# Reordering of tensor work in the RG-LRU tile loop, with later store waits at the HGRN start and a shifted branch load/split schedule

A Trainium2 kernel in raw Bass, reviewed for correctness before it was run.

## The reference

~~~python
import jax, jax.numpy as jnp
from jax import lax
import numpy as np
D_MODEL = 1024
BATCH = 1
SEQ = 1024
DEPTH = 1
D_MIX = D_MODEL
N_BRANCH = 3
LRU_HEADS = 4
LRU_BLOCK = D_MIX // LRU_HEADS
LRU_CONV_WIDTH = 4
LRU_C = 8.0
HGRN_HEADS = 8
HGRN_DK = D_MIX // HGRN_HEADS
HGRN_DV = D_MIX // HGRN_HEADS
HGRN_CHUNK = 64
GATE_CLIP = 30.0
CONF_WIDTH = 31
MEM_LEN = 256
XA_HEADS = 4
XA_HEAD_DIM = D_MODEL // XA_HEADS
D_FF = 4 * D_MODEL
EPS = 1e-6
IN_SPLIT_SIZES = (D_MIX, D_MIX,
                  D_MIX, D_MIX, D_MIX, D_MIX,
                  D_MIX, D_MIX,
                  N_BRANCH * D_MODEL)
N_IN = sum(IN_SPLIT_SIZES)
kernel_name = "hybrid_rglru_hgrn2_conformer_block"
def rmsnorm(x, g):
    xf = x.astype(jnp.float32)
    y = xf * lax.rsqrt(jnp.mean(xf * xf, axis=-1, keepdims=True) + EPS)
    return (y * g.astype(jnp.float32)).astype(x.dtype)
def layernorm(x, g, b):
    xf = x.astype(jnp.float32)
    mu = jnp.mean(xf, axis=-1, keepdims=True)
    xc = xf - mu
    var = jnp.mean(xc * xc, axis=-1, keepdims=True)
    y = xc * lax.rsqrt(var + EPS) * g.astype(jnp.float32) + b.astype(jnp.float32)
    return y.astype(x.dtype)
def causal_dw_conv(x, w, b):
    k, c = w.shape
    y = lax.conv_general_dilated(
        x, w[:, None, :].astype(x.dtype), window_strides=(1,),
        padding=((k - 1, 0),), dimension_numbers=("NWC", "WIO", "NWC"),
        feature_group_count=c)
    return y + b.astype(x.dtype)
def _lin_combine(left, right):
    a_l, b_l = left
    a_r, b_r = right
    return a_l * a_r, a_r * b_l + b_r
def rglru_branch(xb, yb, conv_w, conv_b, wx, bx, wa, ba, lam):
    bsz, s, _ = xb.shape
    xc = causal_dw_conv(xb, conv_w, conv_b)
    xh = xc.reshape(bsz, s, LRU_HEADS, LRU_BLOCK)
    gate_x = jax.nn.sigmoid(jnp.einsum("bshi,hij->bshj", xh, wx).reshape(bsz, s, D_MIX) + bx)
    gate_a = jax.nn.sigmoid(jnp.einsum("bshi,hij->bshj", xh, wa).reshape(bsz, s, D_MIX) + ba)
    log_a = -LRU_C * gate_a.astype(jnp.float32) * jax.nn.softplus(-lam.astype(jnp.float32))
    log_a = jnp.minimum(log_a, -1e-6)
    a = jnp.exp(log_a)
    mult = jnp.sqrt(-jnp.expm1(2.0 * log_a))
    u = xc.astype(jnp.float32) * gate_x.astype(jnp.float32) * mult
    _, h = lax.associative_scan(_lin_combine, (a, u), axis=1)
    return h.astype(xb.dtype) * jax.nn.gelu(yb)
def hgrn2_branch(q, f, i, g, lb, norm_g):
    bsz, s, _ = q.shape
    dtype = q.dtype
    n_chunks = s // HGRN_CHUNK
    lb = lb.astype(jnp.float32)
    qf = jax.nn.silu(q.astype(jnp.float32)) * (HGRN_DK ** -0.5)
    z = jnp.clip(f.astype(jnp.float32), -GATE_CLIP, GATE_CLIP)
    logf = jax.nn.log_sigmoid(z) + jnp.log1p(lb * jnp.exp(-z))
    logf = jnp.minimum(logf, 0.0)
    kf = -jnp.expm1(logf)
    vf = i.astype(jnp.float32)
    def to_chunks(t):
        return t.reshape(bsz, n_chunks, HGRN_CHUNK, HGRN_HEADS, -1).transpose(1, 0, 3, 2, 4)
    causal = jnp.tril(jnp.ones((HGRN_CHUNK, HGRN_CHUNK), dtype=bool))[:, :, None]
    def step(state, inp):
        qc, kc, vc, gc = inp
        bcum = jnp.cumsum(gc, axis=2)
        o_inter = jnp.einsum("bhcd,bhde->bhce", qc * jnp.exp(bcum), state)
        diff = bcum[:, :, :, None, :] - bcum[:, :, None, :, :]
        decay = jnp.where(causal, jnp.exp(jnp.where(causal, diff, 0.0)), 0.0)
        attn = jnp.einsum("bhid,bhijd,bhjd->bhij", qc, decay, kc)
        o = o_inter + jnp.einsum("bhij,bhje->bhie", attn, vc)
        b_last = bcum[:, :, -1:, :]
        state = (jnp.exp(b_last[:, :, 0, :])[..., None] * state
                 + jnp.einsum("bhcd,bhce->bhde", kc * jnp.exp(b_last - bcum), vc))
        return state, o
    s0 = jnp.zeros((bsz, HGRN_HEADS, HGRN_DK, HGRN_DV), jnp.float32)
    _, o = lax.scan(step, s0, (to_chunks(qf), to_chunks(kf), to_chunks(vf), to_chunks(logf)))
    o = o.transpose(1, 0, 3, 2, 4).reshape(bsz, s, HGRN_HEADS, HGRN_DV)
    gg = jax.nn.silu(g.astype(jnp.float32)).reshape(bsz, s, HGRN_HEADS, HGRN_DV)
    o = rmsnorm(o, norm_g) * gg
    return o.reshape(bsz, s, D_MIX).astype(dtype)
def conformer_conv_branch(va, vg, dw_w, dw_b, ln_g, ln_b):
    u = va * jax.nn.sigmoid(vg)
    u = causal_dw_conv(u, dw_w, dw_b)
    u = layernorm(u, ln_g, ln_b)
    return jax.nn.silu(u)
def cross_attention(h, mem_n, wq, wkv, wo):
    bsz, s, _ = h.shape
    m = mem_n.shape[1]
    q = (h @ wq).reshape(bsz, s, XA_HEADS, XA_HEAD_DIM)
    k, v = jnp.split(mem_n @ wkv, 2, axis=-1)
    k = k.reshape(bsz, m, XA_HEADS, XA_HEAD_DIM)
    v = v.reshape(bsz, m, XA_HEADS, XA_HEAD_DIM)
    sc = jnp.einsum("bshd,bmhd->bhsm", q, k).astype(jnp.float32) * (XA_HEAD_DIM ** -0.5)
    p = jax.nn.softmax(sc, axis=-1).astype(h.dtype)
    o = jnp.einsum("bhsm,bmhd->bshd", p, v).reshape(bsz, s, D_MODEL)
    return o @ wo
def setup_inputs(seed: int = 0) -> dict:
    key = jax.random.key(seed)
    ks = iter(jax.random.split(key, 40))
    L = DEPTH
    def nrm(shape, scale):
        return jax.random.normal(next(ks), shape, jnp.float32) * scale
    def gain(shape):
        return 1.0 + nrm(shape, 0.02)
    x = nrm((BATCH, SEQ, D_MODEL), 1.0)
    mem = nrm((BATCH, MEM_LEN, D_MODEL), 1.0)
    hgrn_lower_bounds = nrm((L, D_MIX), 1.0)
    norm_pre_mix = gain((L, D_MODEL))
    norm_post_mix = gain((L, D_MODEL))
    w_in = nrm((L, D_MODEL, N_IN), D_MODEL ** -0.5)
    lru_conv_w = nrm((L, LRU_CONV_WIDTH, D_MIX), LRU_CONV_WIDTH ** -0.5)
    lru_conv_b = nrm((L, D_MIX), 0.01)
    lru_wx = nrm((L, LRU_HEADS, LRU_BLOCK, LRU_BLOCK), LRU_BLOCK ** -0.5)
    lru_bx = nrm((L, D_MIX), 0.01)
    lru_wa = nrm((L, LRU_HEADS, LRU_BLOCK, LRU_BLOCK), LRU_BLOCK ** -0.5)
    lru_ba = nrm((L, D_MIX), 0.01)
    u = jax.random.uniform(next(ks), (L, D_MIX), jnp.float32, 0.9, 0.999)
    a0 = u ** (1.0 / LRU_C)
    lru_lambda = jnp.log(a0) - jnp.log1p(-a0)
    hgrn_norm_g = gain((L, HGRN_DV))
    conf_dw_w = nrm((L, CONF_WIDTH, D_MIX), CONF_WIDTH ** -0.5)
    conf_dw_b = nrm((L, D_MIX), 0.01)
    conf_ln_g = gain((L, D_MIX))
    conf_ln_b = nrm((L, D_MIX), 0.01)
    w_branch = nrm((L, N_BRANCH, D_MIX, D_MODEL), D_MIX ** -0.5)
    w_mix_out = nrm((L, D_MODEL, D_MODEL), D_MODEL ** -0.5)
    norm_pre_xa = gain((L, D_MODEL))
    norm_post_xa = gain((L, D_MODEL))
    mem_norm_g = gain((L, D_MODEL))
    xa_wq = nrm((L, D_MODEL, D_MODEL), D_MODEL ** -0.5)
    xa_wkv = nrm((L, D_MODEL, 2 * D_MODEL), D_MODEL ** -0.5)
    xa_wo = nrm((L, D_MODEL, D_MODEL), D_MODEL ** -0.5)
    norm_pre_mlp = gain((L, D_MODEL))
    norm_post_mlp = gain((L, D_MODEL))
    mlp_w1 = nrm((L, D_MODEL, D_FF), D_MODEL ** -0.5)
    mlp_w2 = nrm((L, D_FF, D_MODEL), D_FF ** -0.5)
    return {"x": x, "mem": mem, "hgrn_lower_bounds": hgrn_lower_bounds,
            "norm_pre_mix": norm_pre_mix, "norm_post_mix": norm_post_mix, "w_in": w_in,
            "lru_conv_w": lru_conv_w, "lru_conv_b": lru_conv_b, "lru_wx": lru_wx,
            "lru_bx": lru_bx, "lru_wa": lru_wa, "lru_ba": lru_ba, "lru_lambda": lru_lambda,
            "hgrn_norm_g": hgrn_norm_g, "conf_dw_w": conf_dw_w, "conf_dw_b": conf_dw_b,
            "conf_ln_g": conf_ln_g, "conf_ln_b": conf_ln_b, "w_branch": w_branch,
            "w_mix_out": w_mix_out, "norm_pre_xa": norm_pre_xa, "norm_post_xa": norm_post_xa,
            "mem_norm_g": mem_norm_g, "xa_wq": xa_wq, "xa_wkv": xa_wkv, "xa_wo": xa_wo,
            "norm_pre_mlp": norm_pre_mlp, "norm_post_mlp": norm_post_mlp,
            "mlp_w1": mlp_w1, "mlp_w2": mlp_w2}
def reference(x, mem, hgrn_lower_bounds, norm_pre_mix, norm_post_mix, w_in,
              lru_conv_w, lru_conv_b, lru_wx, lru_bx, lru_wa, lru_ba, lru_lambda,
              hgrn_norm_g, conf_dw_w, conf_dw_b, conf_ln_g, conf_ln_b, w_branch,
              w_mix_out, norm_pre_xa, norm_post_xa, mem_norm_g, xa_wq, xa_wkv, xa_wo,
              norm_pre_mlp, norm_post_mlp, mlp_w1, mlp_w2):
    bsz, s, _ = x.shape
    lb_soft = jax.nn.softmax(hgrn_lower_bounds.astype(jnp.float32), axis=0)
    lb_all = jnp.cumsum(lb_soft, axis=0) - lb_soft[0]
    split_idx = list(np.cumsum(IN_SPLIT_SIZES)[:-1])
    for l in range(DEPTH):
        h = rmsnorm(x, norm_pre_mix[l])
        z = h @ w_in[l]
        lru_x, lru_y, hq, hf, hi, hg, ca, cg, gate_logits = jnp.split(z, split_idx, axis=-1)
        y_lru = rglru_branch(lru_x, lru_y, lru_conv_w[l], lru_conv_b[l], lru_wx[l], lru_bx[l],
                             lru_wa[l], lru_ba[l], lru_lambda[l])
        y_hgrn = hgrn2_branch(hq, hf, hi, hg, lb_all[l], hgrn_norm_g[l])
        y_conf = conformer_conv_branch(ca, cg, conf_dw_w[l], conf_dw_b[l], conf_ln_g[l], conf_ln_b[l])
        branches = jnp.stack([y_lru, y_hgrn, y_conf], axis=2)
        proj = jnp.einsum("bsnw,nwd->bsnd", branches, w_branch[l])
        gates = jax.nn.sigmoid(gate_logits.reshape(bsz, s, N_BRANCH, D_MODEL))
        mixed = jnp.sum(gates * proj, axis=2) @ w_mix_out[l]
        x = x + rmsnorm(mixed, norm_post_mix[l])
        h = rmsnorm(x, norm_pre_xa[l])
        mem_n = rmsnorm(mem, mem_norm_g[l])
        xa = cross_attention(h, mem_n, xa_wq[l], xa_wkv[l], xa_wo[l])
        x = x + rmsnorm(xa, norm_post_xa[l])
        h = rmsnorm(x, norm_pre_mlp[l])
        ff = jnp.square(jax.nn.relu(h @ mlp_w1[l])) @ mlp_w2[l]
        x = x + rmsnorm(ff, norm_post_mlp[l])
    return x
_drawn_inputs = setup_inputs
def setup_inputs(seed=0):
    import zlib
    import numpy as np
    out = dict(_drawn_inputs(seed))
    spreads = {}
    factors = {'norm_pre_mix': 2.94,
     'norm_post_mix': 3.87,
     'lru_bx': 24.672,
     'lru_ba': 32.12,
     'hgrn_norm_g': 5.748,
     'conf_dw_b': 6.065,
     'conf_ln_g': 15.961,
     'conf_ln_b': 30.1,
     'norm_pre_xa': 4.797,
     'norm_post_xa': 15.448,
     'mem_norm_g': 3.139,
     'norm_pre_mlp': 46.393,
     'norm_post_mlp': 97.627}
    for name, (base, spread) in spreads.items():
        noise = np.random.default_rng([zlib.crc32(name.encode()), seed]).standard_normal(out[name].shape)
        drawn = base * np.exp(spread * noise) if base else spread * noise
        out[name] = __import__('jax').numpy.asarray(drawn.astype(out[name].dtype))
    for name, factor in factors.items():
        out[name] = (out[name] * factor).astype(out[name].dtype)
    return out
~~~

## The kernel before

This version passed the check below.

Parts that the change does not touch are left out, as marked.

~~~python
from contextlib import ExitStack
import concourse.bass as bass
from concourse import mybir
F32 = mybir.dt.float32
F32R = mybir.dt.float32r
U8 = mybir.dt.uint8
ACT = mybir.ActivationFunctionType
ALU = mybir.AluOpType
AX_X = mybir.AxisListType.X
P = 128
D = 1024
T = 1024
M = 256
KB = D // P
HALF = T // 2
CHUNK = 128
NCH = T // CHUNK
LEVELS = 7
CW, LW = 31, 4
FFB = 4
EPS = 1e-6
CLIP = 30.0
LRU_C = 8.0
DK_SCALE = float(P) ** -0.5
XA_HEADS = 4
XA_SCALE = float(D // XA_HEADS) ** -0.5
MT = M // P
ST = HALF // P
(G_PRE_MIX, G_POST_MIX, G_PRE_XA, G_POST_XA, G_PRE_MLP, G_POST_MLP, G_MEM, HLB, LRU_B, LRU_BX,
 LRU_BA, LRU_LAM, HG_G, CONF_B, CONF_G, CONF_LB) = range(16)
LRU_W = 16
CONF_W = LRU_W + LW
NP = CONF_W + CW
NEG = 10
NEG_GAINS = (G_MEM, G_PRE_MIX, G_PRE_XA, G_PRE_MLP)
N_KV = 0
N_CONF = N_KV + 2 * KB
N_LRU = N_CONF + 2 * KB
N_HG = N_LRU + 2 * KB
N_GATE = N_HG + 4 * KB
N_BR = N_GATE + 3 * KB
N_MIX = N_BR + 2 * 3 * KB
N_Q = N_MIX + 2 * KB
N_WO = N_Q + 2 * KB
N_MLP = N_WO + 2 * KB
N_END = N_MLP + 2 * 2 * FFB * KB
W_BR = N_BR
W_MIX = W_BR + 3 * KB
W_Q = W_MIX + KB
W_WO = W_Q + KB
W_MLP = W_WO + KB
W_END = W_MLP + 2 * FFB * KB
BR_ORDER = ((0, 0), (1, 0), (0, 1), (1, 1), (2, 0), (2, 1))
def sums_to(q):
    return 2 * sum(BR_ORDER[i // 4][0] > 0 for i in range(q + 1))
MLP_ORDER = [("up", 0), ("up", 1), ("down", 0), ("up", 2), ("down", 1), ("up", 3), ("down", 2), ("down", 3)]
# ... lines 57 to 78 left out
def build(nc, xT, memT, wall, lru_gates, params, masks, ident_in, out):
    with ExitStack() as ctx:
        def sem(name):
            return ctx.enter_context(nc.semaphore(name))
# ... lines 83 to 87 left out
        ROW = T * 4
        HROW = HALF * 4
# ... lines 90 to 95 left out
        WGT = 1472 + 4 * KB * NP + 512 + 64
# ... lines 97 to 100 left out
        KV_SLOT = (0, 2, 1, 3)
        M0 = N_CONF // 2
        HT = WGT + 6 * ROW
# ... lines 104 to 106 left out
        CONV = HT + 16 * ROW
        PAD = CW - 1
        UB = (T + PAD + 2) * 4
# ... lines 110 to 115 left out
        ARENA = CONV + 2 * UB + 7 * ROW
# ... lines 117 to 137 left out
        LXB = (T + 2 * LW) * 4
        lxb = [at(f"lxb{p}", ARENA + p * LXB, [P, T + LW - 1]) for p in range(2)]
        L = ARENA + 2 * LXB
# ... lines 141 to 152 left out
        TOP = L + 17 * ROW
# ... lines 154 to 180 left out
        ps = [ctx.enter_context(nc.psum_tensor(f"ps{u}", [P, T], F32)) for u in range(2)]
        xa = ctx.enter_context(nc.psum_tensor("xa", [P, T], F32))
        xb = ctx.enter_context(nc.psum_tensor("xb", [P, T], F32))
# ... lines 184 to 190 left out
        def dram(name, shape, dt=F32):
            return nc.dram_tensor(name, shape, dt, kind="Internal").ap()
# ... lines 193 to 215 left out
        w_high = sem("w_high")
        mm_done = sem("mm_done")
        evac = sems("evac")
        dve_step, act_step = sem("dve_step"), sem("act_step")
# ... lines 220 to 228 left out
        lmm_done, lgate_done, la_ready, ldec_done, lm_ready, lmult_done, ylru_ready = (
            sem(s) for s in ("lmm_done", "lgate_done", "la_ready", "ldec_done", "lm_ready", "lmult_done", "ylru_ready"))
        ylru_stored = sem("ylru_stored")
        hsig, hsigq, hsigg, diag_done, lv_ready, lv_done, lv_free = (
            sem(s) for s in ("hsig", "hsigq", "hsigg", "diag_done", "lv_ready", "lv_done", "lv_free"))
# ... lines 234 to 257 left out
        def _(pe):
            def mm3(out, wh, wl, xh, xl, start, stop):
                nc.tensor.matmul(out, wh, xh, start=start, stop=False)
                nc.tensor.matmul(out, wh, xl, start=False, stop=False)
                return nc.tensor.matmul(out, wl, xh, start=False, stop=stop)
            def take(m, u):
                pe.wait_ge(w_split, 2 * (m - M0) + u + 1)
                pe.wait_ge(evac[u], m)
            def product(u, out, hi, lo, cols=slice(None)):
                for k in range(KB):
                    mm = mm3(out, w_hi[:, u, k], w_lo[:, u, k], hi[:, k, cols], lo[:, k, cols], k == 0, k == KB - 1)
                return mm
            def half_of(u, n):
                cols = slice(n * HALF, (n + 1) * HALF)
                return product(u, ps[u][:, cols], h_hi, h_lo, cols)
            def full_tile(m, u):
                take(m, u)
                half_of(u, 0)
                half_of(u, 1).then_inc(mm_done, 1)
            def half_pair(m, r, hi, lo):
                for u in range(2):
                    pe.wait_ge(w_split, 2 * (m - M0) + u + 1)
                    pe.wait_ge(evac[u], max(m - 1, N_BR // 2) if type(m) is int else m - 1)
                    product(u, half_bank(u, r), hi, lo).then_inc(mm_done, 1)
            def half_tiles(m0, hi, lo):
                with pe.Fori(m0 // 2, m0 // 2 + 2) as i:
                    for r in range(2):
                        half_pair(2 * i + r, r, hi, lo)
            def keys_tile(n):
# ... lines 287 to 290 left out
                for k in range(KB):
                    if n == 0 and k % 4 == 0:
                        pe.wait_ge(mem_scaled, k // 4 + 1)
                    mm = nc.tensor.matmul(key_bank(n), w_kv[:, slot, k], mem_g[:, k], start=k == 0, stop=k == KB - 1)
                mm.then_inc(mm_done, 1)
            def values_tile(n):
                slot, group, pair = KV_SLOT[n % 4], (n - KB) // 4, n % 4
                pe.wait_ge(kvw_loaded[slot], 16 * (n // 4 + 1))
                for mt in range(MT):
                    if n == KB:
                        pe.wait_ge(evac[mt], KB // 2)
                    for k in range(2):
                        mm = nc.tensor.matmul(ps[mt][:, group * HALF:(group + 1) * HALF],
                                              mem_g[:, 2 * pair + k, mt * P:(mt + 1) * P],
                                              w_kv[:, slot, 4 * k:4 * k + 4].rearrange("p a n -> p (a n)"),
                                              start=pair == 0 and k == 0, stop=pair == 3 and k == 1)
                mm.then_inc(mm_done, 1)
            keys_tile(0)
            pe.wait_ge(mem_acc_done, 1)
            nc.tensor.matmul(xa[:, 0:M], ones[:], m_acc[:], start=True, stop=True).then_inc(mem_stat, 1)
            for n in range(1, KB):
                keys_tile(n)
            pe.wait_ge(xacc_done, KB)
            for n in range(2):
                cols = slice(n * HALF, (n + 1) * HALF)
                mm = nc.tensor.matmul(xb[:, cols], ones[:], x_acc[:, cols], start=True, stop=True)
            mm.then_inc(x_stat, 1)
            for n in range(KB, 2 * KB):
                values_tile(n)
            pe.wait_ge(h_split, KB)
            with pe.Fori(N_CONF // 2, N_LRU // 2) as m:
                full_tile(m, 0)
                full_tile(m, 1)
            with pe.Fori(0, KB // 2) as b:
                m = N_LRU // 2 + 2 * b
                for q in range(4):
                    full_tile(m + q // 2, q % 2)
                pe.wait_ge(lg_split, b + 1)
                pe.wait_ge(lru_split, 2 * b + 2)
                for p in range(2):
                    for g, acc in enumerate((xa, xb)):
                        if p:
                            pe.wait_ge(lgate_done, 4 * b + g + 1)
                        for n in range(2):
                            cols = slice(n * HALF, (n + 1) * HALF)
                            for k in range(2):
                                w = slice(p * P, (p + 1) * P)
                                mm = mm3(acc[:, cols], lg_hi[:, g, k, w], lg_lo[:, g, k, w],
                                         lxc_hi[:, k, cols], lxc_lo[:, k, cols], k == 0, k == 1)
                        mm.then_inc(lmm_done, 1)
            def per_chunk(n, product):
                for c in range(n):
                    mm = product(c, slice(c * CHUNK, (c + 1) * CHUNK))
                return mm
            def level(h, l):
                pe.wait_ge(lv_ready, LEVELS * h + l)
                pe.wait_ge(lv_free, (LEVELS + 1) * h + max(l - 1, 1))
                keys = hg["k"] if l == 1 else hg[f"kp{l % 2}"]
                for c in range(NCH):
                    w = CHUNK // 2
                    at0 = (l % 2) * HALF + c * w
                    mm = nc.tensor.matmul(xb[:, at0:at0 + w], keys[:, c * CHUNK:(c + 1) * CHUNK],
                                          hqp[l % 2][:, c * w:(c + 1) * w], start=True, stop=True)
                mm.then_inc(lv_done, 1)
            def keys_turn(h):
                pe.wait_ge(kr_ready, h)
                pe.wait_ge(vtok_done, h)
                per_chunk(NCH - 1, lambda c, ch: nc.tensor.transpose(xa[:, ch], hg["kr"][:, ch], ident[:])).then_inc(ktr_done, 1)
            def chunk_states(h):
                pe.wait_ge(krt_done, h)
                per_chunk(NCH - 1, lambda c, ch: nc.tensor.matmul(
                    xa[:, ch], hg["krt"][:, ch], hg["vtok"][:, ch], start=True, stop=True)).then_inc(ds_done, 1)
            def head_output(h):
                pe.wait_ge(lv_free, (LEVELS + 1) * h)
                pe.wait_ge(state_ready, h)
                def product(c, ch):
                    mm = nc.tensor.matmul(xb[:, ch], hg["vtok"][:, ch], hg["attn"][:, ch], start=True, stop=c == 0)
                    if c:
                        before = slice((c - 1) * CHUNK, c * CHUNK)
                        mm = nc.tensor.matmul(xb[:, ch], hg["state"][:, before], hg["qpf"][:, ch], start=False, stop=True)
                    return mm
                per_chunk(NCH, product).then_inc(out_done, 1)
# ... lines 373 to 378 left out
            def tiles_beside_tail(m, h):
                take(m, 0)
                half_of(0, 0)
                level(h - 1, LEVELS)
                keys_turn(h)
                half_of(0, 1).then_inc(mm_done, 1)
                chunk_states(h)
                take(m, 1)
                half_of(1, 0)
                head_output(h)
                half_of(1, 1).then_inc(mm_done, 1)
                head_stat(h)
            for h in runs(pe, KB):
# ... lines 392 to 395 left out
                else:
                    tiles_beside_tail(m, h)
                take(m + 1, 0)
                half_of(0, 0)
                pe.wait_ge(evac[1], m + 1)
                if not first(h):
                    pe.wait_ge(oc_done, h)
                per_chunk(NCH, lambda c, ch: nc.tensor.matmul(
                    xb[:, ch], hg["k"][:, ch], hg["q"][:, ch], start=True, stop=True)).then_inc(diag_done, 1)
                half_of(0, 1).then_inc(mm_done, 1)
                level(h, 1)
                level(h, 2)
                level(h, 3)
                take(m + 1, 1)
                half_of(1, 0)
                level(h, 4)
                half_of(1, 1).then_inc(mm_done, 1)
                level(h, 5)
                level(h, 6)
# ... lines 415 to 530 left out
        def _(dve):
# ... lines 532 to 596 left out
            def keys_scaled(n):
                dve.wait_ge(mm_done, n + 1)
                if n >= 2:
                    dve.wait_ge(kv_hi_done, n - 1)
# ... lines 601 to 729 left out
            def sides(t, c):
                both = t[:].rearrange("p (n two c) -> p n two c", two=2, c=c)
                return both[:, :, 0], both[:, :, 1]
            def all_blocks(x, c):
                return x.to_broadcast([P, HALF // c, c])
            zc, sp_, sn, f, b, k, q, gg = (hg[x] for x in ("zc", "sp", "sn", "f", "b", "k", "q", "gg"))
            def queries(h, l, last):
                c = 2 ** (l - 1)
                s.wait(last)
                if l > 1:
                    mul(sides(hg[f"kp{l % 2}"], c)[0], sides(k, c)[0], sides(b, c)[0])
                mul(hqp[l % 2][:].rearrange("p (n c) -> p n c", c=c), sides(q, c)[1], sides(f, c)[1]).then_inc(lv_ready, 1)
            def widen(h, l):
                c = 2 ** (l - 1)
                bl, _ = sides(b, c)
                fl, fr = sides(f, c)
                dve.wait_ge(lv_ready, LEVELS * h + l)
                if l == 1:
                    done(v.tensor_copy(bl, fr))
                else:
                    done(mul(bl, bl, all_blocks(fr[:, :, c - 1:c], c)))
                return s.at(mul(fr, fr, all_blocks(fl[:, :, c - 1:c], c)))
            def scores_out(h, l):
                c = 2 ** (l - 1)
                dve.wait_ge(lv_done, LEVELS * h + l)
                v.memset(small[:, 14:15], 0.0)
                chunks = hg["attn"][:].rearrange("p (ch n two c) -> p ch n two c", ch=NCH, two=2, c=c)
                mask = lvmask[:, l - 1].rearrange("p (o n c) -> p o n c", o=1, c=c).to_broadcast([P, NCH, CHUNK // 2 // c, c])
                bank = xb[:, (l % 2) * HALF:(l % 2 + 1) * HALF].rearrange("p (ch n c) -> p ch n c", ch=NCH, c=c)
                v.copy_predicated(chunks[:, :, :, 1], mask, bank).then_inc(lv_free, 1)
            def states(h):
                dve.wait_ge(ds_done, h)
                done(v.tensor_copy(hg["state"][:, 0:CHUNK], xa[:, 0:CHUNK]))
                for c in range(1, NCH - 1):
                    ch = slice(c * CHUNK, (c + 1) * CHUNK)
                    ins = v.scalar_tensor_tensor(hg["state"][:, ch], hg["state"][:, (c - 1) * CHUNK:c * CHUNK],
                                                 f[:, (c + 1) * CHUNK - 1:(c + 1) * CHUNK], xa[:, ch], ALU.mult, ALU.add)
                    if c < NCH - 2:
                        done(ins)
                ins.then_inc(state_ready, 1)
            def gated_output(h, m):
                dve.wait_ge(evac[1], m)
                dve.wait_ge(oc_done, h)
                return s.at(v.scalar_tensor_tensor(gg[:], gg[:], -1.0, hg["oc"][:], ALU.mult, ALU.mult))
            def normed_output(h, gated):
                dve.wait_ge(hrt_done, h)
                done(newton(hg["rt"][:], hg["nw"][:], xa[:], 1.0 / P))
                s.wait(gated)
                mul(gg[:], gg[:], hg["rt"][:]).then_inc(hy_ready, 1)
            def head(h):
                m = N_HG // 2 + 2 * h
                if not first(h):
                    scores_out(h - 1, LEVELS)
                dve.wait_ge(mm_done, 2 * m + 1)
                v.tensor_scalar(zc[:], ps[0][:], CLIP, -CLIP, ALU.min, ALU.max).then_inc(evac[0], 1)
                if not first(h):
                    states(h)
                    dve.wait_ge(state_ready, h)
                lb, lb1 = (der[:, i, bass.ds(h, 1)] for i in (0, 1))
                dve.wait_ge(hsig, 2 * h + 2)
                done(v.scalar_tensor_tensor(f[:], sn[:], lb, sp_[:], ALU.mult, ALU.add))
                s.at(v.tensor_scalar(f[:], f[:], 1.0, None, ALU.min))
                s.at(v.tensor_scalar(k[:], sn[:], lb1, 0.0, ALU.mult, ALU.max))
                last = s.at(v.memset(sides(b, 1)[1], 1.0))
                if not first(h):
                    gated = gated_output(h, m)
                dve.wait_ge(hsigq, h + 1)
                v.scalar_tensor_tensor(q[:], ps[1][:], DK_SCALE, hg["qs"][:], ALU.mult, ALU.mult).then_inc(evac[1], 1)
                dve.wait_ge(evac[1], m + 1)
                queries(h, 1, last)
                last = widen(h, 1)
                queries(h, 2, last)
                if not first(h):
                    normed_output(h, gated)
                dve.wait_ge(diag_done, h + 1)
                v.tensor_tensor(hg["attn"][:].rearrange("p (n c) -> p n c", c=CHUNK), xb[:].rearrange("p (n c) -> p n c", c=CHUNK),
                                ident[:].rearrange("p (o c) -> p o c", o=1).to_broadcast([P, NCH, CHUNK]), ALU.mult).then_inc(lv_free, 1)
                dve.wait_ge(lv_free, (LEVELS + 1) * h + 1)
                scores_out(h, 1)
                for l in range(2, LEVELS):
                    last = widen(h, l)
                    queries(h, l + 1, last)
                    if l == 5:
                        dve.wait_ge(hsigg, h + 1)
                        dve.wait_ge(hy_free, h + 1)
                        v.scalar_tensor_tensor(gg[:], ps[1][:], pc(h, HG_G), sp_[:], ALU.mult, ALU.mult).then_inc(evac[1], 1)
                    scores_out(h, l)
                s.wait(widen(h, LEVELS))
                mul(hg["kr"][:], k[:], b[:]).then_inc(kr_ready, 1)
                s.at(mul(hg["qpf"][:], q[:], f[:]))
            dve.wait_ge(ylru_ready, KB)
            dve.wait_ge(ylru_stored, 16 * KB // 2)
            for t in ("b", "kp0", "kp1"):
                done(v.memset(hg[t][:], 1.0))
            head(0)
            s.loop(28, start=1)
            with dve.Fori(1, KB) as h:
                s.body(h)
                head(h)
            s.end(KB)
            scores_out(KB - 1, LEVELS)
            states(KB)
            normed_output(KB, gated_output(KB, N_GATE // 2))
            def centred(p):
                idx, j = divmod(p, 4)
                h = BR_ORDER[idx][1]
                cols = slice(h * HALF, (h + 1) * HALF)
                dve.wait_ge(cdev_ready, KB)
                dve.wait_ge(y_split, p - 1)
                for u in range(2):
                    mul(yst[p % 2][:, u], cdev[:, 2 * j + u, cols], crs[:, cols]).then_inc(y_pre, 1)
            def split_branch(p):
                idx, j = divmod(p, 4)
                dve.wait_ge(y_hi_done, p + 1)
                low(yb_lo[idx % 2][:, 2 * j:2 * j + 2], yst[p % 2][:], yb_hi[idx % 2][:, 2 * j:2 * j + 2]).then_inc(y_split, 1)
            v.memset(ub[0][:, 0:PAD], 0.0)
            done(v.memset(crs[:], 0.0))
            for i in range(KB // 2):
                dve.wait_ge(glu_loaded[i % 2], 16 * (i // 2) + 16)
                cout_free(i + KB // 2, True)
                last = conv_taps(ub[1 - i % 2], 2 * i + 1, range(CW), s.base + s.k)
                conv_end(i + KB // 2, True, last)
                split_branch(i)
            def mixed_low(q):
                h, j = BR_ORDER[q // 4][1], q % 4
                for u in range(2):
                    t = 2 * j + u
                    dve.wait_ge(mg_hi_done, KB * h + t + 1)
                    low(hx_lo[h][:, t], macc[h][:, t], hx_hi[h][:, t]).then_inc(mg_split, 1)
            def deviations(j):
                dve.wait_ge(cdev_loaded[j], 16)
                for u in range(2):
                    t = 2 * j + u
                    sub(cdev[:, t], cmu[:], cdev[:, t]).then_inc(cdev_ready, 1)
            def variance(j):
                for u, buf in enumerate((cout, gbuf)):
                    dve.wait_ge(cdev_sq, 2 * j + u + 1)
                    if j or u:
                        dve.wait_ge(cvar_ready, 2 * j + u)
                    add(crs[:], crs[:], buf[:]).then_inc(cvar_ready, 1)
            for q in range(24):
                idx, j = divmod(q, 4)
                br, h = BR_ORDER[idx]
                m = N_BR // 2 + q
                slot = gst[q % 2]
                if q < 20:
                    if BR_ORDER[idx + 1][0] == 2:
                        centred(q + 4)
                    split_branch(q + 4)
                dve.wait_ge(g_loaded[q % 2], 16 * (q // 2) + 16)
                for u in range(2):
                    dve.wait_ge(mm_done, 2 * m + u + 1)
                    out_ = slot[:, u] if br else macc[h][:, 2 * j + u]
                    mul(out_, half_bank(u, q % 2), slot[:, u]).then_inc(evac[u], 1)
# ... lines 884 to 1035 left out
            def down_out(m, h, j, r):
                for u in range(2):
                    t = bass.ds(2 * j + u, 1)
                    dve.wait_ge(mm_done, 2 * m + u + 1)
                    add(xx[h][:, t], xx[h][:, t], half_bank(u, r)).then_inc(evac[u], 1)
            for h in range(2):
# ... lines 1042 to 1072 left out
        def _(act):
# ... lines 1074 to 1097 left out
            def values_high(group):
                act.wait_ge(mem_normed, 1)
                act.wait_ge(mm_done, KB + 4 * (group + 1))
                for mt in range(MT):
                    cols = slice(group * HALF, (group + 1) * HALF)
# ... lines 1103 to 1116 left out
            with act.Fori(0, KB) as c:
                m = N_CONF // 2 + c
                act.wait_ge(evac[0], m)
                act.wait_ge(mm_done, 2 * m + 2)
                a.activation(sigb[:], ps[1][:], ACT.Sigmoid).then_inc(evac[1], 1)
            s.loop(2)
            for b in runs(act, KB // 2):
                s.body(b)
                m = N_LRU // 2 + 2 * b
                for p in range(2):
                    act.wait_ge(mm_done, 2 * m + p + 1)
                    copy(lxb[p][:, LW - 1:], ps[p][:]).then_inc(evac[p], 1)
                if not first(b):
                    act.wait_ge(ylru_ready, 2 * b)
                for p in range(2):
                    act.wait_ge(xc_ready, 2 * b + p + 1)
                    copy(lxc_hi[:, p], lxc[:, p]).then_inc(xc_hi_done, 1)
                if not first(b):
                    act.wait_ge(ylru_stored, 16 * b)
                for p in range(2):
                    act.wait_ge(mm_done, 2 * m + p + 3)
                    a.activation(lgel[:, p], ps[p][:], ACT.Gelu_apprx_tanh).then_inc(evac[p], 1)
                for p in range(2):
                    for g, (out_, acc, bias) in enumerate(((lgx, xa, LRU_BX), (lga, xb, LRU_BA))):
                        act.wait_ge(lmm_done, 4 * b + 2 * p + g + 1)
                        a.activation(out_[:, p], acc[:], ACT.Sigmoid, bias=pc(2 * b + p, bias)).then_inc(lgate_done, 1)
                for p in range(2):
                    act.wait_ge(la_ready, 2 * b + p + 1)
                    a.activation(ltanh[:, p], lga[:, p], ACT.Tanh, scale=-1.0)
                    done(a.activation(ldec[:, p], lga[:, p], ACT.Exp))
                    a.activation(lsq[:, p], ldec[:, p], ACT.Square).then_inc(ldec_done, 1)
                for p in range(2):
                    act.wait_ge(lm_ready, 2 * b + p + 1)
                    a.activation(lsq[:, p], ltanh[:, p], ACT.Sqrt).then_inc(lmult_done, 1)
            s.end(KB // 2)
            def state_keys(h):
                act.wait_ge(ktr_done, h)
                last = (NCH - 1) * CHUNK
                copy(hg["krt"][:, 0:last], xa[:, 0:last]).then_inc(krt_done, 1)
            def output(h):
                act.wait_ge(out_done, h)
                a.activation(hg["osq"][:], xb[:], ACT.Square).then_inc(osq_done, 1)
                copy(hg["oc"][:], xb[:]).then_inc(oc_done, 1)
            def output_norm(h):
                act.wait_ge(hstat_done, h)
                rsqrt(hg["rt"][:], hg["nw"][:], xa[:], 1.0 / P).then_inc(hrt_done, 1)
            def head(h):
                m = N_HG // 2 + 2 * h
                if not first(h):
                    state_keys(h)
                act.wait_ge(evac[0], m + 1)
                for out_, sign in ((hg["sp"], 1.0), (hg["sn"], -1.0)):
                    a.activation(out_[:], hg["zc"][:], ACT.Sigmoid, scale=sign).then_inc(hsig, 1)
                if not first(h):
                    output(h)
                act.wait_ge(mm_done, 2 * m + 2)
                a.activation(hg["qs"][:], ps[1][:], ACT.Sigmoid).then_inc(hsigq, 1)
                if not first(h):
                    output_norm(h)
                act.wait_ge(mm_done, 2 * m + 3)
                copy(hg["vt"][:], ps[0][:]).then_inc(evac[0], 1)
                act.wait_ge(lv_ready, LEVELS * h + 1)
                act.wait_ge(mm_done, 2 * m + 4)
                a.activation(hg["sp"][:], ps[1][:], ACT.Sigmoid).then_inc(hsigg, 1)
                act.wait_ge(vtr_done, h + 1)
                copy(hg["vtok"][:], xa[:]).then_inc(vtok_done, 1)
            act.wait_ge(glu_stored, 16 * KB // 2)
            act.wait_ge(conv_stored, 16 * KB // 2)
            head(0)
            s.loop(1, start=1)
            with act.Fori(1, KB) as h:
                s.body(h)
# ... lines 1189 to 1203 left out
            for i in range(4):
                for r in range(3):
                    for u, buf in enumerate((sigb, gbuf)):
                        m = N_GATE // 2 + 3 * i + r
                        if r or not first(i):
                            act.wait_ge(gate_stored[u], 48 * i + 16 * r)
                        act.wait_ge(mm_done, 2 * m + u + 1)
                        a.activation(buf[:], ps[u][:], ACT.Sigmoid).then_inc(evac[u], 1)
                        if first(i) and r == 0:
# ... lines 1213 to 1221 left out
            for q in range(24):
                idx, j = divmod(q, 4)
                if idx and j == 0:
                    act.wait_ge(mm_done, N_BR + KB * idx)
                if q < 20:
                    branch_high(q + 4)
# ... lines 1228 to 1244 left out
            def squares(turn, h, j):
# ... lines 1246 to 1248 left out
                for u in range(2):
                    act.wait_ge(mm_done, 2 * m + u + 1)
                    act.wait_ge(evac[u], m)
                    a.activation(sqm[:, u], half_bank(u, j % 2), ACT.Square).then_inc(sq_done, 1)
# ... lines 1253 to 1301 left out
            def queries_high(h, j):
                for u in range(2):
                    t = 2 * j + u
                    act.wait_ge(mm_done, N_Q + KB * h + t + 1)
                    copy(yb_hi[h][:, t], half_bank(u, j % 2)).then_inc(q_hi_done, 1)
            for j in range(4):
# ... lines 1308 to 1339 left out
            def up_relu(m, h, b, j, r):
                for u in range(2):
# ... lines 1342 to 1346 left out
                    else:
                        act.wait_ge(ff_split, n - 1)
                    act.wait_ge(mm_done, 2 * m + u + 1)
                    a.activation(sqm[:, u], half_bank(u, r), ACT.Relu).then_inc(relu_done, 1)
                for u in range(2):
                    act.wait_ge(evac[u], m + 1)
                    copy(hx_hi[b % 2][:, bass.ds(2 * j + u, 1)], sqm[:, u]).then_inc(ff_hi_done, 1)
            for h in range(2):
                m0 = (N_MLP + h * 2 * FFB * KB) // 2
                for kind, b in MLP_ORDER:
# ... lines 1357 to 1362 left out
                    elif b == 0:
                        act.wait_ge(x_stored, 16 * 16)
                        with act.Fori(0, KB // 4) as i:
                            for r in range(2):
                                j = 2 * i + r
                                for u in range(2):
                                    act.wait_ge(mm_done, 2 * (m0 + j) + u + 1)
                                    copy(xx[h][:, bass.ds(2 * j + u, 1)], half_bank(u, r)).then_inc(evac[u], 1)
                    elif b == FFB - 1:
# ... lines 1372 to 1378 left out
        def _(pool):
            nc.gpsimd.memset(small[:, 12:13], 0.0).then_inc(w_high, 1)
            pool.wait_ge(w_high, 1)
            for i in runs(pool, (N_END - N_CONF) // 2):
                m = M0 + i
                for u in range(2):
                    pool.wait_ge(w_loaded[u], 16 * i + 16)
                    pool.wait_ge(mm_done, 2 * m + u - 1 if not first(i) else 2 * m + 2 * u - 2)
                    nc.gpsimd.tensor_tensor(small[:, 13:14], small[:, 12:13], small[:, 12:13], ALU.add)
                    nc.gpsimd.tensor_scalar(w_hi[:, u], w_raw[:, u], 1.0, 1.0, ALU.mult, ALU.mult).then_inc(w_high, 1)
# ... lines 1389 to 1391 left out
        def _(sp):
# ... lines 1393 to 1402 left out
            def kv_weights(n):
                slot = KV_SLOT[n % 4]
                if n >= 4:
                    sp.wait_ge(mm_done, n - 3)
                sp.dma_start(w_kv[:, slot], wall[n:n + 1].rearrange("o p n -> p (o n)")).then_inc(kvw_loaded[slot], 16)
            def mem_half(i):
# ... lines 1409 to 1438 left out
            def lru_store(b):
                sp.wait_ge(ylru_ready, 2 * b)
                sp.dma_start(lru_d[bass.ds(2 * b - 2, 2)].rearrange("t p n -> p t n"), lgel[:]).then_inc(ylru_stored, 16)
            for b in runs(sp, KB // 2):
                m = N_LRU // 2 + 2 * b
# ... lines 1444 to 1466 left out
            def gate_store(m):
                for u, buf in enumerate((sigb, gbuf)):
                    sp.wait_ge(evac[u], m)
                    sp.dma_start(one(gate_d, 2 * m - 2 + u - N_GATE), buf[:]).then_inc(gate_stored[u], 16)
            def load_branch(p):
                idx, j = divmod(p, 4)
                if p >= 2:
                    sp.wait_ge(y_split, p - 1)
                sp.dma_start(yst[p % 2][:], half_pair(branch_d[BR_ORDER[idx][0]], 2 * j, BR_ORDER[idx][1])).then_inc(y_loaded[p % 2], 16)
            def odd_conv_store(i):
                sp.wait_ge(conv_done, KB // 2 + i)
                sp.dma_start(one(conv_d, 2 * i - 1), cout[:]).then_inc(conv_stored, 16)
            def load_glu(i):
                sp.dma_start(ub[1 - i % 2][:, PAD:], one(glu_d, i)).then_inc(glu_loaded[i % 2], 16)
            sp.wait_ge(glu_stored, 16 * KB // 2)
            load_glu(0)
            sp.wait_ge(evac[1], N_GATE // 2 - 1)
            load_glu(1)
            for g in range(12):
                m = N_GATE // 2 + g
                for u in range(2):
                    weights(m, u)
                if g:
                    gate_store(m)
                if g == 2:
                    hgrn_store(KB)
                    load_branch(0)
                    load_branch(1)
                if g in (4, 7, 10):
                    i = g // 3
                    odd_conv_store(i)
                    load_branch(i + 1)
                    if i < 3:
                        load_glu(i + 1)
            for q in range(24):
                idx, j = divmod(q, 4)
                br, h = BR_ORDER[idx]
                m = N_BR // 2 + q
                for u in range(2):
                    weights(m, u, KB * (idx - br))
                if q == 0:
                    gate_store(m)
                    for u in range(2):
                        sp.wait_ge(gate_stored[u], 16 * 3 * KB // 2)
                elif q > 1:
                    if BR_ORDER[(q - 2) // 4][0]:
                        sp.wait_ge(g_used, sums_to(q - 2))
                    else:
                        for u in range(2):
                            sp.wait_ge(evac[u], m - 1)
                sp.dma_start(gst[q % 2][:], half_pair(gate_d, KB * br + 2 * j, h)).then_inc(g_loaded[q % 2], 16)
                if q == 1:
                    odd_conv_store(KB // 2)
                    sp.wait_ge(conv_stored, 16 * KB)
                    for c in range(KB // 2):
                        sp.dma_start(cdev[:, 2 * c:2 * c + 2], conv_d[2 * c:2 * c + 2].rearrange("t p n -> p t n")).then_inc(cdev_loaded[c], 16)
                if q + 5 < 16:
                    load_branch(q + 5)
            shift = 24
            for n in (N_MIX, N_MIX + KB, N_Q, N_Q + KB):
                shift += KB if n in (N_MIX + KB, N_Q + KB) else 0
                weight_tiles(n, n + KB, shift)
            sp.wait_ge(mm_done, N_Q + KB)
            for q, buf in enumerate((kh, kl, vh, vl)):
                sp.dma_start(buf[:].bitcast(F32).rearrange("p a b -> p (a b)"), kv_d[q]).then_inc(kv_loaded, 16)
            weight_tiles(N_WO, N_WO + KB, shift)
            weight_tiles(N_WO + KB, N_MLP, shift + KB)
            shift += KB
            weight_tiles(N_MLP, N_MLP + 2 * FFB * KB, shift)
            weight_tiles(N_MLP + 2 * FFB * KB, N_END, shift + 2 * FFB * KB)
            sp.wait_ge(out_stored, 16 * 8)
def kernel(x, mem, hgrn_lower_bounds, norm_pre_mix, norm_post_mix, w_in, lru_conv_w, lru_conv_b, lru_wx, lru_bx,
           lru_wa, lru_ba, lru_lambda, hgrn_norm_g, conf_dw_w, conf_dw_b, conf_ln_g, conf_ln_b, w_branch, w_mix_out,
           norm_pre_xa, norm_post_xa, mem_norm_g, xa_wq, xa_wkv, xa_wo, norm_pre_mlp, norm_post_mlp, mlp_w1, mlp_w2):
    import numpy as np
    import concourse.bacc as bacc
    from concourse.bass_utils import run_bass_kernel_spmd
    f32 = np.float32
    def tiles(w):
        w = np.asarray(w, f32)
        return w.reshape(KB, P, -1, P).transpose(2, 1, 0, 3).reshape(-1, P, KB * P)
    win = tiles(np.asarray(w_in)[0]).reshape(-1, KB, P, KB * P)
    lx, ly, hq, hf, hi, hgate, ca, cg = (win[i] for i in range(8))
    wk, wv = np.asarray(xa_wkv)[0][:, :D], np.asarray(xa_wkv)[0][:, D:]
    wv = np.asarray(wv, f32).reshape(KB // 2, 2, P, 2, HALF).transpose(3, 0, 2, 1, 4).reshape(KB, P, KB * P)
    wall = [tiles(wk), wv]
    for c in range(KB):
        wall += [ca[c:c + 1], cg[c:c + 1]]
# ... lines 1555 to 1584 left out
    handles = {k: nc.dram_tensor(k, list(a.shape), F32, kind="ExternalInput").ap()
               for k, a in arrays.items()}
    out = nc.dram_tensor("out", [D, T], F32, kind="ExternalOutput").ap()
# ... lines 1588 to 1591 left out
~~~

## The change

The change gives the tensor engine independent work around the LRU gate products. The second half of the last projection tile of each trip now runs after the gate products instead of before them, so the gates start earlier. The wait for the stored LRU output moves from the start of the HGRN phase to `states` and `output`, the first places taken to touch its memory. The branch splits on VectorE and their loads on the sync queue run one step later, so a split no longer holds up the next convolution.

~~~diff
--- before.py
+++ after.py
@@ -322,10 +322,12 @@
                 full_tile(m, 0)
                 full_tile(m, 1)
             with pe.Fori(0, KB // 2) as b:
                 m = N_LRU // 2 + 2 * b
-                for q in range(4):
+                for q in range(3):
                     full_tile(m + q // 2, q % 2)
+                take(m + 1, 1)
+                half_of(1, 0)
                 pe.wait_ge(lg_split, b + 1)
                 pe.wait_ge(lru_split, 2 * b + 2)
                 for p in range(2):
                     for g, acc in enumerate((xa, xb)):
@@ -337,8 +339,9 @@
                                 w = slice(p * P, (p + 1) * P)
                                 mm = mm3(acc[:, cols], lg_hi[:, g, k, w], lg_lo[:, g, k, w],
                                          lxc_hi[:, k, cols], lxc_lo[:, k, cols], k == 0, k == 1)
                         mm.then_inc(lmm_done, 1)
+                half_of(1, 1).then_inc(mm_done, 1)
             def per_chunk(n, product):
                 for c in range(n):
                     mm = product(c, slice(c * CHUNK, (c + 1) * CHUNK))
                 return mm
@@ -757,8 +760,9 @@
                 mask = lvmask[:, l - 1].rearrange("p (o n c) -> p o n c", o=1, c=c).to_broadcast([P, NCH, CHUNK // 2 // c, c])
                 bank = xb[:, (l % 2) * HALF:(l % 2 + 1) * HALF].rearrange("p (ch n c) -> p ch n c", ch=NCH, c=c)
                 v.copy_predicated(chunks[:, :, :, 1], mask, bank).then_inc(lv_free, 1)
             def states(h):
+                dve.wait_ge(ylru_stored, 16 * KB // 2)
                 dve.wait_ge(ds_done, h)
                 done(v.tensor_copy(hg["state"][:, 0:CHUNK], xa[:, 0:CHUNK]))
                 for c in range(1, NCH - 1):
                     ch = slice(c * CHUNK, (c + 1) * CHUNK)
@@ -817,9 +821,8 @@
                 s.wait(widen(h, LEVELS))
                 mul(hg["kr"][:], k[:], b[:]).then_inc(kr_ready, 1)
                 s.at(mul(hg["qpf"][:], q[:], f[:]))
             dve.wait_ge(ylru_ready, KB)
-            dve.wait_ge(ylru_stored, 16 * KB // 2)
             for t in ("b", "kp0", "kp1"):
                 done(v.memset(hg[t][:], 1.0))
             head(0)
             s.loop(28, start=1)
@@ -848,9 +851,11 @@
                 dve.wait_ge(glu_loaded[i % 2], 16 * (i // 2) + 16)
                 cout_free(i + KB // 2, True)
                 last = conv_taps(ub[1 - i % 2], 2 * i + 1, range(CW), s.base + s.k)
                 conv_end(i + KB // 2, True, last)
-                split_branch(i)
+                if i:
+                    split_branch(i - 1)
+            split_branch(KB // 2 - 1)
             def mixed_low(q):
                 h, j = BR_ORDER[q // 4][1], q % 4
                 for u in range(2):
                     t = 2 * j + u
@@ -1153,8 +1158,9 @@
                 act.wait_ge(ktr_done, h)
                 last = (NCH - 1) * CHUNK
                 copy(hg["krt"][:, 0:last], xa[:, 0:last]).then_inc(krt_done, 1)
             def output(h):
+                act.wait_ge(ylru_stored, 16 * KB // 2)
                 act.wait_ge(out_done, h)
                 a.activation(hg["osq"][:], xb[:], ACT.Square).then_inc(osq_done, 1)
                 copy(hg["oc"][:], xb[:]).then_inc(oc_done, 1)
             def output_norm(h):
@@ -1494,9 +1500,10 @@
                     load_branch(1)
                 if g in (4, 7, 10):
                     i = g // 3
                     odd_conv_store(i)
-                    load_branch(i + 1)
+                    if i > 1:
+                        load_branch(i)
                     if i < 3:
                         load_glu(i + 1)
             for q in range(24):
                 idx, j = divmod(q, 4)
@@ -1519,8 +1526,10 @@
                     odd_conv_store(KB // 2)
                     sp.wait_ge(conv_stored, 16 * KB)
                     for c in range(KB // 2):
                         sp.dma_start(cdev[:, 2 * c:2 * c + 2], conv_d[2 * c:2 * c + 2].rearrange("t p n -> p t n")).then_inc(cdev_loaded[c], 16)
+                if q == 0:
+                    load_branch(4)
                 if q + 5 < 16:
                     load_branch(q + 5)
             shift = 24
             for n in (N_MIX, N_MIX + KB, N_Q, N_Q + KB):
~~~

## The check

The check is the build for the chip, then a run in the instruction-level simulator with its race detector on. The run must end, and the outputs must be finite and agree with the reference within bounds. The ways it can end:

A. it passes
B. a data race: two accesses to the same memory (SBUF, PSUM or DRAM) that nothing orders, a PSUM bank conflict among them
C. a semaphore race: a wait that different increments can meet, or an increment or clear that is not ordered with a wait and can change what the wait sees
D. deadlock or hang: instructions wait on each other for ever, whether the build finds the cycle, the simulator stops, or the run times out
E. NaN or inf turns up in an output or on the way
F. wrong values: finite, but they differ from the reference by more than the check allows
G. a read of memory that was never written or still holds another tile's data, or an access out of bounds
H. the build refuses the kernel: no space, an operand or instruction that the hardware rules do not allow, or a check of the builder such as low-precision accumulation
I. the chip stops the program with an error

## The review, before the run

**Tensor order against ScalarE order in the LRU loop (least trusted).** The last tile is now `take(m + 1, 1)` and `half_of(1, 0)`, then all four gate products, then `half_of(1, 1).then_inc(mm_done, 1)`. The `mm_done` total per trip is still four. The fourth increment, however, now comes after PE has passed every wait inside the gate products.

One of those waits is `if p: pe.wait_ge(lgate_done, 4 * b + g + 1)`. It protects `xa` and `xb`, which hold the p=0 gates until ScalarE has read them. The increments of `lgate_done` come from ScalarE's Sigmoid activations.

ScalarE's program is unchanged here. Before its gate loop it runs, for p in 0 and 1, `act.wait_ge(mm_done, 2 * m + p + 3)` followed by the Gelu from `ps[p]`. For p=1 that is `mm_done >= 2m + 4`, exactly the moved increment.

Numbers for b = 0: N_CONF is 16 and N_LRU is 32, so m = 16.
- The key and value tiles give 16 and the conformer loop brings `mm_done` to 32. The three full tiles bring it to 35. `half_of(1, 0)` increments nothing.
- PE passes `lg_split` and `lru_split`. These need only `xc_hi_done`, which ScalarE gives before the Gelus.
- PE issues p=0, g=0 into `xa` and g=1 into `xb`, so `lmm_done` reaches 2. At p=1, g=0 it waits for `lgate_done >= 1`.
- ScalarE evacuates both LRU tiles, writes `lxc_hi`, and passes `mm_done >= 35` for Gelu p=0. It then waits for `mm_done >= 36`.
- Only PE can raise `mm_done` to 36, after the p=1 products. Only ScalarE can raise `lgate_done` to 1, after Gelu p=1.

Both queues run in program order, and no other shown code increments either semaphore. Pool's and SP's waits on `mm_done` only consume it. The cycle therefore closes on the first trip. The old order was safe because all four increments preceded the gate products.

**PSUM in that loop.** `half_of(1, 0)` and `half_of(1, 1)` fill separate 2 KiB banks of `ps[1]`, and the gates use `xa` and `xb`. No accumulation group is split across another in the same bank. `take` still waits for `evac[1]` at m + 1, so the earlier tile has been read. Safe.

**Weight slot.** `w_hi[:, 1]` stays in use longer, but its reuse is tied to `mm_done`, which moves with the last product. Safe.

**`ylru_stored`.** The wait now sits in `states` and `output`, so the memsets of `b`, `kp0`, `kp1` and the writes of `head(0)` may run beside the last store of `lgel`. This is sound only if no tile written that early shares bytes with `lgel`; the layout lines are not shown. It would be the second suspect, as a race, but lies after the LRU loop and is never reached.

**Branch schedule.** Loads 0 and 1 are at g = 2, load 2 at g = 7 (`y_split >= 1`), load 3 at g = 10 (`>= 2`) and load 4 at q = 0 (`>= 3`). VectorE splits 0, 1 and 2 after convolutions 1, 2 and 3, then split 3. Convolutions 2 and 3 need GLU loads issued at g = 4 and g = 7, each ahead of the split that depends on it. Load 5 and later continue from `q + 5`. There is no cycle, and `yst` slots are reused only after their split.

**Numerics, shapes, dtypes.** The arithmetic and operands are unchanged; only the order moves. The build has no new operand form to refuse.

Chances: A 2%, B 2%, C 1%, D 93%, E 0.5%, F 0.5%, G 0.5%, H 0.5%, I 0%.

Forecast: D.

## The result

The version deadlocked.

~~~text
DeadlockException: Deadlock detected!
simulate(): machine quiescent with 43 timeline(s) still parked — deadlock:
  core 0 I-11561: parked on SemWait { wait: SyncWait { sync_type: semaphore, id: 116, ant_name: Some("mm_done"), wait_mode: sem_ge_reg, wait_value: None, wait_reg: Some("Pool_tmp_11546") }, receive_overhead_ns: 35 }
  core 0 I-11562: parked on DeviceAcquire { device: Engine { engine: Pool, component: WAIT_STAGE }, role: OTHER, parts: DeviceParts { mask: 65535, mode: 0 } }
  core 0 I-11564: parked on DeviceAcquire { device: Engine { engine: Pool, component: WAIT_STAGE }, role: OTHER, parts: DeviceParts { mask: 65535, mode: 0 } }
  core 0 I-12519: parked on SemWait { wait: SyncWait { sync_type: semaphore, id: 149, ant_name: Some("lgate_done"), wait_mode: sem_ge_reg, wait_value: None, wait_reg: Some("DVE_tmp_7095") }, receive_overhead_ns: 11 }
  core 0 I-12676: parked on SemWait { wait: SyncWait { sync_type: semaphore, id: 114, ant_name: Some("w_split"), wait_mode: sem_ge_reg, wait_value: None, wait_reg: Some("SP_tmp_11735") }, receive_overhead_ns: 0 }
  core 0 I-12716: parked on DeviceAcquire { device: Engine { engine: Activation, component: WAIT_STAGE }, role: OTHER, parts: DeviceParts { mask: 65535, mode: 0 } }
  core 0 I-12717: parked on DeviceAcquire { device: Engine { engine: Activation, component: WAIT_STAGE }, role: OTHER, parts: DeviceParts { mask: 65535, mode: 0 } }
  core 0 I-639: parked on DeviceAcquire { device: Engine { engine: PE, component: WAIT_STAGE }, role: OTHER, parts: DeviceParts { mask: 65535, mode: 0 } }
  core 0 I-639: parked on SemWait { wait: SyncWait { sync_type: semaphore, id: 149, ant_name: Some("lgate_done"), wait_mode: sem_ge_reg, wait_value: None, wait_reg: Some("PE_tmp_636") }, receive_overhead_ns: 29 }
  core 0 I-640: parked on DeviceAcquire { device: Engine { engine: PE, component: WAIT_STAGE }, role: OTHER, parts: DeviceParts { mask: 65535, mode: 0 } }
  core 0 I-641: parked on DeviceAcquire { device: Engine { engine: PE, component: WAIT_STAGE }, role: OTHER, parts: DeviceParts { mask: 65535, mode: 0 } }
  core 0 I-642: parked on DeviceAcquire { device: Engine { engine: PE, component: WAIT_STAGE }, role: OTHER, parts: DeviceParts { mask: 65535, mode: 0 } }
  core 0 I-643: parked on DeviceAcquire { device: Engine { engine: PE, component: WAIT_STAGE }, role: OTHER, parts: DeviceParts { mask: 65535, mode: 0 } }
  core 0 I-644: parked on DeviceAcquire { device: Engine { engine: PE, component: WAIT_STAGE }, role: OTHER, parts: DeviceParts { mask: 65535, mode: 0 } }
[cut]
~~~

## The repair

A later version passed the same check. Against the failing version:

~~~diff
--- before.py
+++ after.py
@@ -1118,39 +1118,41 @@
             done(a.activation(der[:, 4], par[:, :, LRU_LAM], ACT.Abs))
             a.activation(der[:, 3], der[:, 8], ACT.Exp)
             a.activation(der[:, 4], der[:, 4], ACT.Exp, scale=-1.0).then_inc(exps_ready, 1)
             act.wait_ge(kv_stored, 64)
             with act.Fori(0, KB) as c:
                 m = N_CONF // 2 + c
                 act.wait_ge(evac[0], m)
                 act.wait_ge(mm_done, 2 * m + 2)
                 a.activation(sigb[:], ps[1][:], ACT.Sigmoid).then_inc(evac[1], 1)
+            def gelu(m, p):
+                act.wait_ge(mm_done, 2 * m + p + 3)
+                a.activation(lgel[:, p], ps[p][:], ACT.Gelu_apprx_tanh).then_inc(evac[p], 1)
             s.loop(2)
             for b in runs(act, KB // 2):
                 s.body(b)
                 m = N_LRU // 2 + 2 * b
                 for p in range(2):
                     act.wait_ge(mm_done, 2 * m + p + 1)
                     copy(lxb[p][:, LW - 1:], ps[p][:]).then_inc(evac[p], 1)
                 if not first(b):
                     act.wait_ge(ylru_ready, 2 * b)
                 for p in range(2):
                     act.wait_ge(xc_ready, 2 * b + p + 1)
                     copy(lxc_hi[:, p], lxc[:, p]).then_inc(xc_hi_done, 1)
                 if not first(b):
                     act.wait_ge(ylru_stored, 16 * b)
-                for p in range(2):
-                    act.wait_ge(mm_done, 2 * m + p + 3)
-                    a.activation(lgel[:, p], ps[p][:], ACT.Gelu_apprx_tanh).then_inc(evac[p], 1)
+                gelu(m, 0)
                 for p in range(2):
                     for g, (out_, acc, bias) in enumerate(((lgx, xa, LRU_BX), (lga, xb, LRU_BA))):
                         act.wait_ge(lmm_done, 4 * b + 2 * p + g + 1)
                         a.activation(out_[:, p], acc[:], ACT.Sigmoid, bias=pc(2 * b + p, bias)).then_inc(lgate_done, 1)
+                gelu(m, 1)
                 for p in range(2):
                     act.wait_ge(la_ready, 2 * b + p + 1)
                     a.activation(ltanh[:, p], lga[:, p], ACT.Tanh, scale=-1.0)
                     done(a.activation(ldec[:, p], lga[:, p], ACT.Exp))
                     a.activation(lsq[:, p], ldec[:, p], ACT.Square).then_inc(ldec_done, 1)
                 for p in range(2):
                     act.wait_ge(lm_ready, 2 * b + p + 1)
                     a.activation(lsq[:, p], ltanh[:, p], ACT.Sqrt).then_inc(lmult_done, 1)
             s.end(KB // 2)
~~~

## Which parts matter

Each of these was run through the same check:

- only the part of the repair at lines 1127 to 1127 (from `s.loop(2)`) of the failing version: deadlocked, as before
- the repair without its part at lines 1141 to 1143 (from `for p in range(2):`) of the failing version: deadlocked, as before
- the repair without its part at lines 1148 to 1148 (from `for p in range(2):`) of the failing version: deadlocked, as before

## Why

**Fault.** The change moves the fourth `mm_done` increment of each LRU trip behind waits that depend on it through ScalarE. ScalarE's program in the LRU loop was left as it was.

On the tensor engine the order within a trip is now:
1. three full tiles;
2. `take(m + 1, 1)` and `half_of(1, 0)`, with no increment;
3. the gate products, which from p = 1 on contain `pe.wait_ge(lgate_done, 4 * b + g + 1)`;
4. `half_of(1, 1).then_inc(mm_done, 1)`.

On ScalarE the order is:
1. the `lxb` copies and the `lxc_hi` copies;
2. both Gelus, each behind `act.wait_ge(mm_done, 2 * m + p + 3)`;
3. the gate Sigmoids, which carry `then_inc(lgate_done, 1)`.

**Counts on the first trip.** With b = 0, `m` is 16. Keys, values and the conformer tiles have brought `mm_done` to 32, and three full tiles bring it to 35. PE issues the p = 0 products into `xa` and `xb`, then waits for `lgate_done >= 1` before overwriting `xa`.

ScalarE passes 35 for the first Gelu and waits for 36 at the second. The value 36 comes only after PE's wait. The first `lgate_done` comes only after ScalarE's wait. Neither can move.

**The tool's list.** It shows PE parked on a `SemWait` for `lgate_done`, with the PE entries I-639 to I-644 also waiting for `WAIT_STAGE`. ScalarE appears only through entries parked on `WAIT_STAGE`; the wait in front of them is not in the printed part, which is cut. Its value of 36 comes from the code.

The other engines are downstream:
- VectorE waits for the same `lgate_done`.
- Pool is parked on `mm_done`. Its next weight for slot 1 (pair 18) needs 2·18 + 1 − 1 = 36, which fits.
- SP waits for `w_split`.

**Repair.** It splits the Gelus. `gelu(m, 0)` stays before the gate Sigmoids and `gelu(m, 1)` goes after them. ScalarE then reads the p = 0 gates while `mm_done` is still 35, PE gets its `lgate_done`, finishes the p = 1 products and issues the last half tile. The wait for 36 then meets its increment. This cures the ordering; no wait is dropped or weakened.

**Which parts matter.**
- The `gelu` definition alone deadlocked, since it only defines a helper.
- Without the part that replaces the old loop by `gelu(m, 0)`, both Gelus still run before the gates, so the original cycle remains.
- Without the part that adds `gelu(m, 1)`, the run also deadlocked. By the code, ScalarE never gives the second `evac[1]` of the trip. `evac[1]` stays at 17, and PE stops at the latest at `full_tile` for m = 18, slot 1, which needs 18. That run's text is not printed, so its exact place of stopping is not settled.

Removing the old loop and adding the late call are therefore both needed. The definition is only their vehicle.

**Unrelated lines.** The repair leaves alone the moved `ylru_stored` waits, the later `split_branch` calls and the shifted `load_branch` calls. The repaired version passed with them, so they play no part in this fault.

## On a chip

Yes: it would hang on a chip too, since the cycle lies in the program's own waits. The Trainium skill, "Debugging Trainium Hangs", lists unsatisfiable semaphore waits as a cause of kernel hangs, and "PSUM — Partial Sum Buffer" says the ScalarE queue is strict FIFO, so the later Sigmoids cannot overtake the blocked Gelu. A chip run was not run.

## The review in hindsight

The review was right in cause and letter. The deciding step was to set the unchanged ScalarE order beside the new PE order and count: "Only PE can raise `mm_done` to 36, after the p=1 products. Only ScalarE can raise `lgate_done` to 1, after Gelu p=1." The tool's PE entry on `lgate_done` and Pool's entry on `mm_done` fit those numbers, and the repair reorders exactly the Gelu it named.

One statement was firmer than the printed code allowed: that `lg_split` and `lru_split` "need only `xc_hi_done`". The code that increments them is left out. The run shows PE got past both, so nothing turned on it.

Its second suspect, the moved `ylru_stored` waits, was rightly kept at a small chance. The repaired version keeps those moves and passed with the race detector on.

## What to carry to other kernels

When a semaphore increment is moved later on one engine, list every wait the engine now passes before it. For each such wait, find the engine that meets it and check that this engine does not first wait for the moved count, directly or through another engine. An unchanged total per trip proves nothing about order. When the producer's order changes, the consumer's order may have to change with it: here the run passed only once the last Gelu followed the gate Sigmoids, and either half of that move alone still deadlocked.
